# A change to a kernel

A Trainium2 kernel in Tile. Each change is traced through the code before it is run; then its result is given, and at the end why.

## The inputs

From the reference program:

~~~python
D_MODEL = 1024
BATCH = 1
SEQ = 512
DEPTH = 1
D_CONV = D_MODEL // 2
CONV_WIDTH = 31
GROUP_DIM = 64
N_HEADS = 8
N_KV_HEADS = 2
HEAD_DIM = 64
D_ATTN = N_HEADS * HEAD_DIM
D_KV = N_KV_HEADS * HEAD_DIM
WINDOW = 128
BLOCK = 128
D_IN = 2 * D_CONV + D_ATTN + 2 * D_KV
N_GROUPS = 4
EXPERTS_PER_GROUP = 8
N_EXPERTS = N_GROUPS * EXPERTS_PER_GROUP
TOP_K = 2
D_EXPERT = D_MODEL // 4
ALPHA = (2.0 * DEPTH) ** 0.25
BETA = (8.0 * DEPTH) ** -0.25
EPS = 1e-5
NEG_INF = -1e30
kernel_name = "hymba_conformer_swa_sink_hmoe_deepnorm_adaln"
_drawn_inputs = setup_inputs
def setup_inputs(seed: int = 0) -> dict:
    key = jax.random.key(seed)
    ks = jax.random.split(key, 32)
    L, D = DEPTH, D_MODEL
    nrm = lambda k, shp, s: jax.random.normal(k, shp, jnp.float32) * s
    col_scale = jnp.concatenate([
        jnp.full((2 * D_CONV,), BETA), jnp.ones((D_ATTN + D_KV,)), jnp.full((D_KV,), BETA)])
    return {
        "x": nrm(ks[0], (BATCH, SEQ, D), 1.0),
        "c": nrm(ks[1], (BATCH, D), 1.0),
        "w_ada": nrm(ks[2], (L, D, 6 * D), 0.5 * D ** -0.5),
        "b_ada": nrm(ks[3], (L, 6 * D), 0.02),
        "w_in": nrm(ks[4], (L, D, D_IN), D ** -0.5) * col_scale,
        "b_in": nrm(ks[5], (L, D_IN), 0.02),
        "conv_w": nrm(ks[6], (L, CONV_WIDTH, D_CONV), CONV_WIDTH ** -0.5),
        "conv_b": nrm(ks[7], (L, D_CONV), 0.02),
        "conv_ln_g": 1.0 + nrm(ks[8], (L, D_CONV), 0.02),
        "conv_ln_b": nrm(ks[9], (L, D_CONV), 0.02),
        "conv_out_g": 1.0 + nrm(ks[10], (L, D_CONV), 0.02),
        "sinks": nrm(ks[11], (L, N_HEADS), 0.5),
        "attn_out_g": 1.0 + nrm(ks[12], (L, D_ATTN), 0.02),
        "w_out": nrm(ks[13], (L, D_CONV + D_ATTN, D), (D_CONV + D_ATTN) ** -0.5 * BETA),
        "b_out": nrm(ks[14], (L, D), 0.02),
        "ln1_g": 1.0 + nrm(ks[15], (L, D), 0.02),
        "ln1_b": nrm(ks[16], (L, D), 0.02),
        "w_router_group": nrm(ks[17], (L, D, N_GROUPS), D ** -0.5),
        "b_router_group": nrm(ks[18], (L, N_GROUPS), 0.01),
        "w_router_expert": nrm(ks[19], (L, D, N_EXPERTS), D ** -0.5),
        "b_router_expert": nrm(ks[20], (L, N_EXPERTS), 0.01),
        "w_gate": nrm(ks[21], (L, N_EXPERTS, D, D_EXPERT), D ** -0.5 * BETA),
        "w_up": nrm(ks[22], (L, N_EXPERTS, D, D_EXPERT), D ** -0.5 * BETA),
        "w_down": nrm(ks[23], (L, N_EXPERTS, D_EXPERT, D), D_EXPERT ** -0.5 * BETA),
        "ln2_g": 1.0 + nrm(ks[24], (L, D), 0.02),
        "ln2_b": nrm(ks[25], (L, D), 0.02),
    }
def setup_inputs(seed=0):
    import zlib
    import numpy as np
    out = dict(_drawn_inputs(seed))
    spreads = {}
    factors = {'b_ada': 4.806,
     'b_in': 5.545,
     'conv_b': 7.882,
     'conv_ln_g': 8.0,
     'conv_ln_b': 8.0,
     'conv_out_g': 8.0,
     'sinks': 8.0,
     'attn_out_g': 8.0,
     'b_out': 8.0,
     'ln1_g': 2.848,
     'ln1_b': 2.85,
     'w_router_group': 4.556,
     'b_router_group': 8.0,
     'w_router_expert': 4.519,
     'b_router_expert': 8.0,
     'w_gate': 4.15,
     'w_up': 3.991,
     'w_down': 4.012,
     'ln2_g': 2.859,
     'ln2_b': 2.806}
    for name, (base, spread) in spreads.items():
        noise = np.random.default_rng([zlib.crc32(name.encode()), seed]).standard_normal(out[name].shape)
        drawn = base * np.exp(spread * noise) if base else spread * noise
        out[name] = __import__('jax').numpy.asarray(drawn.astype(out[name].dtype))
    for name, factor in factors.items():
        out[name] = (out[name] * factor).astype(out[name].dtype)
    return out
~~~

## The kernel

This version passes the check below. Parts that the changes do not touch are left out, as marked.

~~~python
from contextlib import ExitStack
import concourse.bass as bass
import concourse.tile as tile
from concourse import mybir
from concourse.masks import make_identity
from concourse._compat import with_exitstack
F32 = mybir.dt.float32
F32R = mybir.dt.float32r
BF = mybir.dt.bfloat16
I32 = mybir.dt.int32
U32 = mybir.dt.uint32
AF = mybir.ActivationFunctionType
ALU = mybir.AluOpType
ET = mybir.EngineType
AX = mybir.AxisListType
P = 128
SEQ = 512
D = 1024
NB = 4
KD = 8
NE = 32
FE = 256
DC = 512
TAPS = 31
# ... lines 25 to 29 left out
def hymba_block(ctx, tc, x, c, w_ada, b_ada, w_in, b_in, conv_w, conv_b, conv_ln_g, conv_ln_b,
                conv_out_g, sinks, attn_out_g, w_out, b_out, ln1_g, ln1_b, w_rg, b_rg, w_re, b_re,
                w_gate, w_up, w_down, ln2_g, ln2_b, out, dbg=None):
    nc = tc.nc
    x, out = x[0], out[0]
    w_ada, b_ada, w_in, w_out = w_ada[0], b_ada[0], w_in[0], w_out[0]
    w_gate, w_up, w_down = w_gate[0], w_up[0], w_down[0]
# ... lines 37 to 42 stand in the diff
    ps = pool("ps", space=bass.MemoryType.PSUM)
    mid = ExitStack()
    pm_ = mid.enter_context(tc.tile_pool(name="mid", bufs=1))
    p1 = ExitStack()
# ... lines 47 to 64 stand in the diff
    def stage_rows(key, src, n):
        r = nrow[0]
        rows[key] = r
        nrow[0] += n
        S.dma_start(stg[r:r + n, :], src)
    stage_rows("c", c[0].rearrange("(k p) -> k p", p=P), 8)
    xacc = cst.tile([P, NB, D], F32, name="xacc")
    for b in range(NB):
        nc.sync.dma_start(xacc[:, b, :], x[b * P:(b + 1) * P, :])
    stage_rows("bu", b_in[0, 0:1024].rearrange("(k p) -> k p", p=P), 8)
    stage_rows("bkv", b_in[0, 1536:1792].rearrange("(k p) -> k p", p=P), 2)
    stage_rows("cb", conv_b[0].rearrange("(k p) -> k p", p=P), 4)
    stage_rows("cg", conv_ln_g[0].rearrange("(k p) -> k p", p=P), 4)
    stage_rows("cbb", conv_ln_b[0].rearrange("(k p) -> k p", p=P), 4)
    stage_rows("cog", conv_out_g[0].rearrange("(k p) -> k p", p=P), 4)
    stage_rows("bo", b_out[0].rearrange("(k p) -> k p", p=P), 8)
    for key, src in (("bq", b_in[0, 1024:1536]), ("ag", attn_out_g[0])):
        r = nrow[0]
        rows[key] = r
        nrow[0] += 4
# ... lines 85 to 91 stand in the diff
    brb = cst.tile([P, 36], F32, name="brb")
    S.dma_start(brb[:, 0:4], bcast(b_rg[0], P))
    S.dma_start(brb[:, 4:36], bcast(b_re[0], P))
    wr = cst.tile([P, KD, 36], F32, name="wr")
    S.dma_start(wr[:, :, 0:4], w_rg[0].rearrange("(p k) g -> p k g", k=KD))
    S.dma_start(wr[:, :, 4:36], w_re[0].rearrange("(p k) g -> p k g", k=KD))
    l1g = cst.tile([P, KD], F32, name="l1g")
    S.dma_start(l1g, ln1_g[0].rearrange("(p k) -> p k", k=KD))
    l1b = cst.tile([P, KD], F32, name="l1b")
    S.dma_start(l1b, ln1_b[0].rearrange("(p k) -> p k", k=KD))
    ident = cst.tile([P, P], F32, name="ident")
    make_identity(nc, ident)
    identb = cst.tile([P, P], BF, name="identb")
    G.tensor_copy(identb, ident)
    bd = cst.tile([P, P], F32, name="bd")
    V.memset(bd, 0.0)
    V.memset(bd[0:64, 0:64], 1.0 / 64)
    V.memset(bd[64:128, 64:128], 1.0 / 64)
    on512 = cst.tile([P, P], F32, name="on512")
    V.memset(on512, 1.0 / DC)
    onesb = cst.tile([P, P], BF, name="onesb")
    V.memset(onesb, 1.0)
# ... lines 114 to 120 stand in the diff
    G.affine_select(out=maskf[:, 128:256], in_=maskf[:, 128:256], pattern=[[-1, P]],
                    compare_op=ALU.is_ge, fill=BIGN, base=0, channel_multiplier=1)
    maskb = cst.tile([P, 256], BF, name="maskb")
    G.tensor_copy(maskb, maskf)
    iota1 = cst.tile([P, 512], F32, name="iota1")
    G.iota(iota1, pattern=[[1, 512]], base=1, channel_multiplier=0, allow_small_or_imprecise_dtypes=True)
    tokc = cst.tile([P, NB], F32, name="tokc")
    G.iota(tokc, pattern=[[P, NB]], base=1, channel_multiplier=1, allow_small_or_imprecise_dtypes=True)
    epst = cst.tile([P, 1], F32, name="epst")
    V.memset(epst, EPS)
    mhalf = cst.tile([P, 1], F32, name="mhalf")
    V.memset(mhalf, -0.5)
    tp = pstp("tp_stg")
    T.transpose(tp[:, :P], stg, ident)
    col = cst.tile([P, P], F32, name="col")
    V.tensor_copy(col, tp[:, :P])
    def C(key, i=0):
        r = rows[key] + i
        return col[:, r:r + 1]
    sil = cst.tile([P, KD], F32, name="sil")
    S.activation(sil, col[:, 0:KD], AF.Silu)
    crep = cst.tile([P, KD, 32], F32, name="crep")
    V.tensor_copy(crep, sil[:, :, None].to_broadcast([P, KD, 32]))
    cw = cst.tile([P, NB, 32], F32, name="cw")
    tp = pstp("tp_cw")
    for g in range(4):
        T.transpose(tp[:, g * 32:g * 32 + TAPS], cws[:, g * P:(g + 1) * P], ident[:TAPS, :TAPS])
    V.tensor_copy(cw[:, :, 0:TAPS], tp[:, :P].rearrange("p (g t) -> p g t", t=32)[:, :, 0:TAPS])
    xT = ph.tile([P, KD, SEQ], F32, tag="b16", name="xT", bufs=1)
    for k in range(KD):
        tp = pstp("tp_x")
        for b in range(NB):
# ... lines 153 to 162 stand in the diff
            for j in range(4):
                T.matmul(acc[j * 32:(j + 1) * 32, :], crep[:, k, :], ck[:, j * 512:(j + 1) * 512],
                         start=k == 0, stop=k == KD - 1, tile_position=(0, j * 32))
            if k < KD - 1:
                yield None
        V.tensor_add(ms, acc, ms)
        yield ms
    def to_col(ms):
        tp = pstp("tp_ms")
        for q in range(4):
            T.transpose(tp[:, q * P:(q + 1) * P], ms[:, q * P:(q + 1) * P], ident)
        return tp.rearrange("p (q j r) -> p j q r", q=4, j=4)[:, :, :, 0]
    ms = list(ada(0))[-1]
    mc = to_col(ms)
    sh1 = cst.tile([P, KD], F32, name="sh1")
    sc1 = cst.tile([P, KD], F32, name="sc1")
    V.tensor_copy(sh1.rearrange("p (j q) -> p j q", j=2), mc[:, 0:2, :])
# ... lines 180 to 214 stand in the diff
    Bc = cst.tile([P, KD], F32, name="Bc")
    flat = modd.rearrange("s j n -> s (j n)")
    def later():
        for ms in ada(1):
# ... lines 219 to 233 stand in the diff
        V.tensor_add(Bc, Bc, sh2)
        Bb = w4("Bb").rearrange("p (k t) -> p k t", k=KD)
        V.tensor_copy(Bb, Bc[:, :, None].to_broadcast([P, KD, P]))
        pl = pstp("tp_rb")
        for k in range(KD):
            T.matmul(pl[:, 0:36], Bb[:, k, :], wr[:, k, :], start=k == 0, stop=k == KD - 1)
        V.tensor_add(brb, brb, pl[:, 0:36])
        V.tensor_mul(wr, wr, Gc[:, :, None].to_broadcast([P, KD, 36]))
    lat = later()
    def step(n):
        for _ in range(n):
            next(lat, None)
# ... lines 246 to 292 stand in the diff
        S.activation(rt, rt, AF.Exp, scale=-0.5)
# ... lines 294 to 398 stand in the diff
    for b in range(NB):
        V.scalar_tensor_tensor(xacc[:, b, :], xacc[:, b, :], ALPHA, row["bo"], op0=ALU.mult, op1=ALU.add)
    wo = []
    for o in range(4):
        ck = chunk(f"wo{o}").rearrange("p (k c) -> p k c", k=2)
        if o < 2:
            nc.sync.dma_start(ck, w_out[o * 256:(o + 1) * 256, :].rearrange("(k p) c -> p k c", p=P))
        else:
            wv = w_out[512:1024, :].rearrange("(s j c) n -> s c j n", s=2, j=4)
# ... lines 408 to 435 stand in the diff
        G.tensor_tensor(rst, ve, mhalf, op=ALU.pow)
        nmr = small("nmr", 1)
        V.scalar_tensor_tensor(nmr, mv[:, 0:1], -1.0, rst, op0=ALU.mult, op1=ALU.mult)
# ... lines 439 to 454 stand in the diff
        lg = small("lg", 36)
        V.tensor_add(lg, pl[:, 0:36], brb)
        V.tensor_copy(gtl[:, 0:4], lg[:, 0:4])
        g8 = small("g8", 8)
        V.max(out=g8, in_=gtl)
        gi = small("gi", 8, U32)
        V.max_index(gi, g8, gtl)
        gf = small("gf", 1)
        V.tensor_copy(gf, gi[:, 0:1])
        ng = small("ng", 1)
# ... lines 465 to 476 left out
        V.max(out=e8, in_=em)
# ... lines 478 to 484 left out
        es2 = small("es2", 1)
        S.activation(ee, e8[:, 0:2], AF.Exp, bias=ne, accum_out=es2)
        den = small("den", 1)
        V.tensor_mul(den, es2, gs)
        rden = small("rden", 1)
        V.reciprocal(rden, den)
        w2 = small("w2", 2)
        V.tensor_scalar(w2, ee, rden, None, op0=ALU.mult)
        E = small("E", 64)
        for k in range(2):
# ... lines 495 to 500 stand in the diff
                     skip_group_check=True)
        rk = small("rk", 2)
        rscr = small("rscr", 32)
        for k in range(2):
            V.scalar_tensor_tensor(rscr, E[:, k * 32:(k + 1) * 32], 1.0, prk[:, b * 32:(b + 1) * 32],
                                   op0=ALU.mult, op1=ALU.mult, accum_out=rk[:, k:k + 1])
        for k in range(2):
            Ek = E[:, k * 32:(k + 1) * 32]
            L = ph.tile([P, P], F32R, tag="L", name="L", bufs=2)
            V.tensor_scalar(L[:, 0:32], Ek, tokc[:, b:b + 1], None, op0=ALU.mult)
            V.tensor_scalar(L[:, 32:64], Ek, w2[:, k:k + 1], None, op0=ALU.mult)
# ... lines 512 to 520 stand in the diff
    V.tensor_copy(cnt, prk[:, 256:288])
    tab = cst.tile([P, 544], F32, name="tab")
    V.memset(tab[:, 512:544], 0.0)
    V.tensor_copy(tab[:, 0:512], ptab)
    NS = 8 + 4 * 32
    tk = cst.tile([P, NS], F32, name="tk")
    gt = cst.tile([P, NS], F32, name="gt")
    psl = pstp("tp_sl")
    idv = ident.rearrange("p (a j q) -> p a j q", a=4, j=4)
    for j in range(4):
        T.matmul(psl[j * 32:(j + 1) * 32, 0:32], tab[:, 0:32], idv[:, :, j, :], start=True, stop=True,
                 tile_position=(0, j * 32))
    bsl = cst.tile([P, 32], F32, name="bsl")
    V.tensor_copy(bsl, psl[:, 0:32])
    V.tensor_copy(tk[:, 0:8], bsl[:, 0:8])
    V.tensor_add(gt[:, 0:8], bsl[:, 8:16], bsl[:, 16:24])
# ... lines 537 to 543 stand in the diff
    ixa = cst.tile([P, NS], F32, name="ixa")
    V.tensor_scalar(ixa, tk, 0.0, NOSLOT, op0=ALU.is_equal, op1=ALU.mult)
    idx = cst.tile([P, NS], I32, name="idx")
    V.scalar_tensor_tensor(idx, tk, -1.0, ixa, op0=ALU.add, op1=ALU.add)
    if "xhd" in dbg:
        nc.sync.dma_start(dbg["xhd"], xhd)
        nc.sync.dma_start(dbg["x1d"].rearrange("(b p) n -> p b n", p=P), xacc)
        nc.sync.dma_start(dbg["tk"], tk)
        nc.sync.dma_start(dbg["gt"], gt)
        nc.sync.dma_start(dbg["cnt"], cnt)
# ... lines 554 to 560 stand in the diff
        G.memset(t, 0.0)
# ... lines 562 to 587 stand in the diff
                             bounds_check=SEQ - 1, oob_is_err=False)
    def to_xt(xg, nm):
        xt = mo.tile([P, KD, P], F32, tag="xt" + nm, name="xt" + nm, bufs=1)
        for hf in range(2):
            tp = pstp("tp_g")
            for q in range(4):
                T.transpose(tp[:, q * P:(q + 1) * P], xg[:, (4 * hf + q) * P:(4 * hf + q + 1) * P], ident)
            for q in range(4):
                k = 4 * hf + q
                if q % 2:
                    V.tensor_scalar(xt[:, k, :], tp[:, q * P:(q + 1) * P], Gc[:, k:k + 1], Bc[:, k:k + 1],
                                    op0=ALU.mult, op1=ALU.add)
                else:
                    S.activation(xt[:, k, :], tp[:, q * P:(q + 1) * P], AF.Identity, bias=Bc[:, k:k + 1],
# ... lines 602 to 608 stand in the diff
                         start=k == 0, stop=k == KD - 1, tile_position=(0, c0))
        sg = mo.tile([P, FE], F32, tag="sg", name="sg" + nm, bufs=2)
        S.activation(sg, gu[:, 0:FE], AF.Silu)
        a = mo.tile([P, FE], F32, tag="a", name="a" + nm, bufs=2)
        V.tensor_mul(a, sg, gu[:, FE:2 * FE])
        return a
    def down(slot, a, parts, nm):
        oh = mo.tile([P, SEQ], F32R, tag="oh" + nm, name="oh" + nm, bufs=1)
        V.tensor_scalar(oh, iota1, tk[:, slot:slot + 1], None, op0=ALU.is_equal)
        tp = pstp("tp_a")
        for q in range(2):
            T.transpose(tp[:, q * P:(q + 1) * P], a[:, q * P:(q + 1) * P], ident)
        at = mo.tile([P, 2, P], F32, tag="at", name="at" + nm, bufs=2)
        V.tensor_copy(at.rearrange("p k t -> p (k t)"), tp[:, 0:256])
        yh = mo.tile([P, D], F32R, tag="yh" + nm, name="yh" + nm, bufs=1)
# ... lines 624 to 630 stand in the diff
                             tile_position=(0, c0))
            yg = mo.tile([P, 512], F32, tag="yg", name="yg", bufs=2)
            V.scalar_tensor_tensor(yg, py, gt[:, slot:slot + 1], g2r[:, fs], op0=ALU.mult, op1=ALU.mult)
            S.activation(yh[:, fs], yg, AF.Copy)
            V.tensor_sub(yl[:, fs], yg, yh[:, fs].bitcast(F32))
        return oh, yh, yl
    def combine(oh, yh, yl):
# ... lines 638 to 654 stand in the diff
            gather(8 + e, xgb[2 + j])
        if q < 7:
            gather(q + 1, xgb[(q + 1) % 2])
        a = gate_up(xt, parts, "b")
        if pend:
# ... lines 660 to 666 stand in the diff
                               skip_runtime_bounds_check_because="counts of 512 tokens")
            def more(i, j=j, e=e, n=n):
                with tc.If(n > 32 + P * i):
# ... lines 670 to 672 left out
                    ax = gate_up(to_xt(xgb[2 + j], "x"), [(0, P, w[e])], "x")
                    combine(*down(slot, ax, [(0, P, w[e])], "x"))
# ... lines 675 to 680 stand in the diff
        S.dma_start(rows2[:, i, :], bcast(src, P))
    for b in range(NB):
        t = xacc[:, b, :]
        st = mo.tile([P, 12], F32, tag="stf", name="stf", bufs=2)
        for hf in range(2):
            V.bn_stats(st[:, hf * 6:(hf + 1) * 6], t[:, hf * 512:(hf + 1) * 512])
        mv = mo.tile([P, 2], F32, tag="mvf", name="mvf", bufs=2)
        V.bn_aggr(mv, st)
        ve = mo.tile([P, 1], F32, tag="vef", name="vef", bufs=2)
        V.tensor_scalar(ve, mv[:, 1:2], EPS, None, op0=ALU.add)
        rst = mo.tile([P, 1], F32, tag="rstf", name="rstf", bufs=2)
        G.tensor_tensor(rst, ve, mhalf, op=ALU.pow)
        nmr = mo.tile([P, 1], F32, tag="nmrf", name="nmrf", bufs=2)
        V.scalar_tensor_tensor(nmr, mv[:, 0:1], -1.0, rst, op0=ALU.mult, op1=ALU.mult)
        S.activation(t, t, AF.Identity, bias=nmr, scale=rst)
        V.tensor_mul(t, t, rows2[:, 0, :])
        V.tensor_add(t, t, rows2[:, 1, :])
# ... lines 698 to 705 stand in the diff
_OUTS = [((1, 512, 1024), 'float32')]
def kernel(**inputs):
# ... lines 708 to 712 left out
    for name in _INS:
        a = _np.ascontiguousarray(inputs[name])
        arrays[f"in_{name}_dram"] = a
        args.append(nc.dram_tensor(f"in_{name}_dram", a.shape, mybir.dt.from_np(a.dtype), kind="ExternalInput").ap())
    for i, (shape, dtype) in enumerate(_OUTS):
        dt = mybir.dt.from_np(_np.dtype(dtype))
        args.append(nc.dram_tensor(f"out_{i}_dram", shape, dt, kind="ExternalOutput").ap())
# ... lines 720 to 723 left out
~~~

## The check

Each version is built for the chip and then run in the instruction-level simulator with its race detector on. The run must end, and the outputs must be finite and agree with the reference within bounds. A version can fail by a data race, a semaphore race, a deadlock, NaN or inf, wrong values, a read of memory that it has not written, or a refusal by the build. The simulator fills memory that was never written with NaN and refuses most reads of bytes that still belong to an earlier tile. Tile gives a tile its slot at its first write; tiles of one tag take their slots in the order in which the code first writes them, while other ready work may be reordered; a deadlock over slots is found when the kernel is built.

## Change 1, to the kernel above

~~~diff
--- before.py
+++ after.py
@@ -37,6 +37,7 @@
     dbg = dbg or {}
     def pool(name, bufs=1, **kw):
         return ctx.enter_context(tc.tile_pool(name=name, bufs=bufs, **kw))
+    ctx.enter_context(tc.manual_schedule())
     cst = pool("cst")
     ringA = pool("ringA", NRA)
     dram = pool("dram", space=bass.MemoryType.DRAM)
@@ -47,18 +48,22 @@
     ph = p1.enter_context(tc.tile_pool(name="ph", bufs=1, side="right"))
     inp = ExitStack()
     pi = inp.enter_context(tc.tile_pool(name="inp", bufs=1, side="right"))
-    def psmm(name):
-        return ps.tile([P, 512], F32, tag="mm", name=name, bufs=6)
+    def psA(name):
+        return ps.tile([P, 512], F32, tag="A", name=name, bufs=4)
+    def psB(name):
+        return ps.tile([P, 512], F32, tag="B", name=name, bufs=2)
     def pstp(name):
         return ps.tile([P, 512], F32, tag="tp", name=name, bufs=2)
     def w4(name, dt=F32):
         return ph.tile([P, D], dt, tag="w4", name=name, bufs=4)
+    def k2(name, dt=F32):
+        return ph.tile([P, 512], dt, tag="k2", name=name, bufs=3)
     def bcast(ap, n):
         return bass.AP(tensor=ap.tensor, offset=ap.offset, ap=[[0, n]] + [list(a) for a in ap.ap])
     V, S, T, G = nc.vector, nc.scalar, nc.tensor, nc.gpsimd
     def chunk(name):
         return ringA.tile([P, 2048], F32, tag="ck", name=name)
-    stg = ph.tile([P, P], F32, name="stg")
+    stg = k2("stg")[:, 0:P]
     V.memset(stg, 0.0)
     rows = {}
     nrow = [0]
@@ -85,7 +90,7 @@
         sv = src.rearrange("(s j c) -> s j c", s=2, j=4)
         for s in range(2):
             S.dma_start(stg[r:r + 4, s * 64:(s + 1) * 64], sv[s])
-    cws = ph.tile([TAPS, DC], F32, name="cws")
+    cws = k2("cws")[0:TAPS, :]
     S.dma_start(cws, conv_w[0])
     sinkb = cst.tile([P, 8], F32, name="sinkb")
     S.dma_start(sinkb, bcast(sinks[0], P))
@@ -114,7 +119,7 @@
     triu = cst.tile([P, P], BF, name="triu")
     G.affine_select(out=triu, in_=onesb, pattern=[[1, P]], compare_op=ALU.is_gt, fill=0.0,
                     base=0, channel_multiplier=-1)
-    maskf = ph.tile([P, 256], F32, name="maskf")
+    maskf = k2("maskf")[:, 0:256]
     V.memset(maskf, 0.0)
     G.affine_select(out=maskf[:, 0:128], in_=maskf[:, 0:128], pattern=[[1, P]],
                     compare_op=ALU.is_gt, fill=BIGN, base=0, channel_multiplier=-1)
@@ -153,10 +158,10 @@
             T.transpose(tp[:, b * P:(b + 1) * P], xacc[:, b, k * P:(k + 1) * P], ident)
         (V.tensor_copy if k % 2 else S.copy)(xT[:, k, :], tp)
     def ada(s):
-        acc = psmm(f"ada{s}")
-        ms = ph.tile([P, 512], F32, tag="ms", name=f"ms{s}", bufs=2)
+        acc = psB(f"ada{s}")
+        ms = k2(f"ms{s}")
         for j in range(4):
-            S.dma_start(ms[j * 32:(j + 1) * 32, :], bcast(b_ada[s * 2048 + j * 512:s * 2048 + (j + 1) * 512], 32))
+            (S if s == 0 else G).dma_start(ms[j * 32:(j + 1) * 32, :], bcast(b_ada[s * 2048 + j * 512:s * 2048 + (j + 1) * 512], 32))
         for k in range(KD):
             ck = chunk(f"wa{s}_{k}")
             nc.sync.dma_start(ck, w_ada[k * P:(k + 1) * P, s * 2048:(s + 1) * 2048])
@@ -180,35 +185,31 @@
     V.tensor_scalar(sc1.rearrange("p (j q) -> p j q", j=2), mc[:, 2:4, :], 1.0, None, op0=ALU.add)
     hh = pi.tile([P, KD, SEQ], F32R, name="hh")
     hl = pi.tile([P, KD, SEQ], F32R, name="hl")
-    for k in range(KD):
-        S.activation(hh[:, k, :], xT[:, k, :], AF.Identity, bias=sh1[:, k:k + 1], scale=sc1[:, k:k + 1])
-        V.tensor_scalar(xT[:, k, :], xT[:, k, :], sc1[:, k:k + 1], sh1[:, k:k + 1],
-                        op0=ALU.mult, op1=ALU.add)
-        V.tensor_sub(hl[:, k, :], xT[:, k, :], hh[:, k, :].bitcast(F32))
-    def split(srcs, nm):
-        hi = w4("whi" + nm, F32R).rearrange("p (k c) -> p k c", k=KD)
-        lo = w4("wlo" + nm, F32R).rearrange("p (k c) -> p k c", k=KD)
+    def make_h(ks):
+        for k in ks:
+            S.activation(hh[:, k, :], xT[:, k, :], AF.Identity, bias=sh1[:, k:k + 1], scale=sc1[:, k:k + 1])
+            V.tensor_scalar(xT[:, k, :], xT[:, k, :], sc1[:, k:k + 1], sh1[:, k:k + 1],
+                            op0=ALU.mult, op1=ALU.add)
+            V.tensor_sub(hl[:, k, :], xT[:, k, :], hh[:, k, :].bitcast(F32))
+    def load_in(name, c0, c1=None):
+        ck = chunk(name).rearrange("p (k c) -> p k c", k=KD)
+        if c1 is None:
+            nc.sync.dma_start(ck, w_in[:, c0:c0 + 256].rearrange("(k p) c -> p k c", p=P))
+        else:
+            for s, c in enumerate((c0, c1)):
+                nc.sync.dma_start(ck[:, :, s * P:(s + 1) * P], w_in[:, c:c + P].rearrange("(k p) c -> p k c", p=P))
+        return ck
+    def split(srcs, nm, halves=(0, 1), got=None):
+        hi, lo = got or [w4(n + nm, F32R).rearrange("p (k c) -> p k c", k=KD) for n in ("whi", "wlo")]
         w = P // len(srcs)
-        for a in range(2):
+        for a in halves:
             for i, src in enumerate(srcs):
                 ks, cs = slice(4 * a, 4 * a + 4), slice(i * w, (i + 1) * w)
                 S.activation(hi[:, ks, cs], src[:, ks, :], AF.Copy)
                 V.tensor_sub(lo[:, ks, cs], src[:, ks, :], hi[:, ks, cs].bitcast(F32))
         return hi, lo
-    def mm3(acc, hi, lo, ah, al, ks=range(KD)):
-        ks = list(ks)
-        for i, k in enumerate(ks):
-            T.matmul(acc, hi[:, k, :], ah(k), start=i == 0, stop=False)
-            T.matmul(acc, hi[:, k, :], al(k), start=False, stop=False)
-            T.matmul(acc, lo[:, k, :], ah(k), start=False, stop=i == len(ks) - 1)
-    def proj(srcs, nm):
-        hi, lo = split(srcs, nm)
-        acc = psmm(nm)
-        mm3(acc, hi, lo, lambda k: hh[:, k, :], lambda k: hl[:, k, :])
-        return acc
     modd = dram.tile([2, 4, 512], F32, name="modd")
     g1 = cst.tile([P, KD], F32, name="g1")
-    gbo = cst.tile([P, KD], F32, name="gbo")
     sh2 = cst.tile([P, KD], F32, name="sh2")
     sc2 = cst.tile([P, KD], F32, name="sc2")
     Gc = cst.tile([P, KD], F32, name="Gc")
@@ -219,15 +220,15 @@
             yield
         mc = to_col(ms)
         V.tensor_copy(g1.rearrange("p (j q) -> p j q", j=2), mc[:, 0:2, :])
-        V.tensor_mul(gbo, g1, col[:, rows["bo"]:rows["bo"] + 8])
         for j in range(4):
-            S.dma_start(modd[0, j:j + 1, :], ms[j * 32:j * 32 + 1, :])
+            G.dma_start(modd[0, j:j + 1, :], ms[j * 32:j * 32 + 1, :])
         for ms in ada(2):
             yield
         for j in range(4):
-            S.dma_start(modd[1, j:j + 1, :], ms[j * 32:j * 32 + 1, :])
-        S.dma_start(sh2, flat[0, 1024:2048].rearrange("(p k) -> p k", k=KD))
-        S.dma_start(sc2, flat[1, 0:1024].rearrange("(p k) -> p k", k=KD))
+            G.dma_start(modd[1, j:j + 1, :], ms[j * 32:j * 32 + 1, :])
+        G.dma_start(sh2, flat[0, 1024:2048].rearrange("(p k) -> p k", k=KD))
+        G.dma_start(sc2, flat[1, 0:1024].rearrange("(p k) -> p k", k=KD))
+    def router_weights():
         V.tensor_scalar(sc2, sc2, 1.0, None, op0=ALU.add)
         V.tensor_mul(Gc, l1g, sc2)
         V.tensor_mul(Bc, l1b, sc2)
@@ -246,47 +247,104 @@
     vp = pm_.tile([P, 4, 30 + SEQ], F32, name="vp")
     V.memset(vp[:, :, 0:30], 0.0)
     y = ph.tile([P, KD, SEQ], F32, tag="b16", name="y", bufs=1)
-    for g in range(4):
-        ck = chunk(f"wu{g}").rearrange("p (k c) -> p k c", k=KD)
-        for s in range(2):
-            nc.sync.dma_start(ck[:, :, s * P:(s + 1) * P],
-                              w_in[:, s * DC + g * P:s * DC + (g + 1) * P].rearrange("(k p) c -> p k c", p=P))
-        pa = proj([ck[:, :, 0:P]], "pa")
-        pb = proj([ck[:, :, P:2 * P]], "pb")
-        sg = pm_.tile([P, 512], F32, tag="sg", name="sg", bufs=2)
-        S.activation(sg, pb, AF.Sigmoid, bias=C("bu", 4 + g))
-        V.scalar_tensor_tensor(vp[:, g, 30:], pa, C("bu", g), sg, op0=ALU.add, op1=ALU.mult)
-        step(2)
     qT = y[:, 4:8, :]
     kz = pm_.tile([P, 2, SEQ], F32, name="kz")
-    V.memset(kz, 0.0)
+    G.memset(kz, 0.0)
     vt = pm_.tile([P, NB, P], F32, name="vt")
-    cq = []
-    for s in range(2):
-        ck = chunk(f"wq{s}").rearrange("p (k c) -> p k c", k=KD)
-        nc.sync.dma_start(ck, w_in[:, 1024 + s * 256:1024 + (s + 1) * 256].rearrange("(k p) c -> p k c", p=P))
-        cq.append(ck)
-        step(2)
+    vtaps, ptaps = [], []
+    def conv_group(g):
+        yps = []
+        def v0():
+            V.tensor_scalar(y[:, g, :], vp[:, g, 0:SEQ], cw[:, g, 0:1], C("cb", g), op0=ALU.mult, op1=ALU.add)
+        def v(j):
+            V.scalar_tensor_tensor(y[:, g, :], vp[:, g, j:j + SEQ], cw[:, g, j:j + 1], y[:, g, :],
+                                   op0=ALU.mult, op1=ALU.add)
+        def p0():
+            if g >= 2:
+                merges.pop(0)()
+            yps.append(pm_.tile([P, SEQ], F32, tag="yp", name="yp", bufs=2))
+            S.activation(yps[0], vp[:, g, 1:1 + SEQ], AF.Copy, scale=cw[:, g, 1:2])
+        def p(j):
+            t = pm_.tile([P, SEQ], F32, tag="yt", name="yt", bufs=2)
+            S.activation(t, vp[:, g, j:j + SEQ], AF.Copy, scale=cw[:, g, j:j + 1])
+            G.tensor_tensor(yps[0], yps[0], t, op=ALU.add)
+        vtaps.append(v0)
+        ptaps.append(p0)
+        for j in range(2, TAPS):
+            if j <= NPT:
+                ptaps.append(lambda j=j: p(j))
+            else:
+                vtaps.append(lambda j=j: v(j))
+        return lambda: V.tensor_add(y[:, g, :], y[:, g, :], yps[0])
+    merges = []
+    def fill(nv, np_):
+        for lst, n in ((vtaps, nv), (ptaps, np_)):
+            for _ in range(min(n, len(lst))):
+                lst.pop(0)()
+    units, cks = [], {}
+    def u_src(g, half):
+        if half == 0:
+            cks["u", g] = load_in(f"wu{g}", g * P, DC + g * P)
+        return [cks["u", g][:, :, half * P:(half + 1) * P]]
+    def q_src(j):
+        if j == 0:
+            for s in range(2):
+                cks["q", s] = load_in(f"wq{s}", 1024 + s * 256)
+        return [cks["q", s][:, :, j * 64:(j + 1) * 64] for s in range(2)]
+    def kv_src(half):
+        if half == 0:
+            cks["kv"] = load_in("wkv", 1536)
+        return [cks["kv"][:, :, half * P:(half + 1) * P]]
+    held = {}
+    def post_ua(g, acc):
+        held["ua"] = acc
+    def post_ub(g, acc):
+        sg = pm_.tile([P, 512], F32, tag="sg", name="sg", bufs=2)
+        S.activation(sg, acc, AF.Sigmoid, bias=C("bu", 4 + g))
+        V.scalar_tensor_tensor(vp[:, g, 30:], held["ua"], C("bu", g), sg, op0=ALU.add, op1=ALU.mult)
+        merges.append(conv_group(g))
+    def post_q(j, acc):
+        S.activation(qT[:, j, :], acc, AF.Identity, bias=C("bq", j))
+    def post_k(acc):
+        S.activation(kz[0:64, 0, :], acc[0:64, :], AF.Identity, bias=C("bkv", 0)[0:64])
+        S.activation(kz[64:128, 1, :], acc[64:128, :], AF.Identity, bias=C("bkv", 0)[64:128])
+    def post_v(acc):
+        vT = pm_.tile([P, 512], F32, tag="sg", name="vT", bufs=2)
+        S.activation(vT, acc, AF.Identity, bias=C("bkv", 1))
+        tp = pstp("tp_v")
+        for b in range(NB):
+            T.transpose(tp[:, b * P:(b + 1) * P], vT[:, b * P:(b + 1) * P], ident)
+        V.tensor_copy(vt.rearrange("p b c -> p (b c)"), tp)
+    for g in range(4):
+        units.append((f"u{g}a", lambda g=g: u_src(g, 0), lambda a, g=g: post_ua(g, a)))
+        units.append((f"u{g}b", lambda g=g: u_src(g, 1), lambda a, g=g: post_ub(g, a)))
     for j in range(4):
-        acc = proj([ck[:, :, j * 64:(j + 1) * 64] for ck in cq], f"pq{j}")
-        S.activation(qT[:, j, :], acc, AF.Identity, bias=C("bq", j))
-    ck = chunk("wkv").rearrange("p (k c) -> p k c", k=KD)
-    nc.sync.dma_start(ck, w_in[:, 1536:1792].rearrange("(k p) c -> p k c", p=P))
-    acc = proj([ck[:, :, 0:P]], "pk")
-    S.activation(kz[0:64, 0, :], acc[0:64, :], AF.Identity, bias=C("bkv", 0)[0:64])
-    S.activation(kz[64:128, 1, :], acc[64:128, :], AF.Identity, bias=C("bkv", 0)[64:128])
-    acc = proj([ck[:, :, P:2 * P]], "pvv")
-    vT = pm_.tile([P, 512], F32, tag="sg", name="vT", bufs=2)
-    S.activation(vT, acc, AF.Identity, bias=C("bkv", 1))
-    tp = pstp("tp_v")
-    for b in range(NB):
-        T.transpose(tp[:, b * P:(b + 1) * P], vT[:, b * P:(b + 1) * P], ident)
-    V.tensor_copy(vt.rearrange("p b c -> p (b c)"), tp)
+        units.append((f"q{j}", lambda j=j: q_src(j), lambda a, j=j: post_q(j, a)))
+    units.append(("k", lambda: kv_src(0), post_k))
+    units.append(("v", lambda: kv_src(1), post_v))
+    make_h(range(0, 4))
+    cur = split(units[0][1](), units[0][0])
+    make_h(range(4, 8))
+    for i, (nm, src, post) in enumerate(units):
+        nxt = split(units[i + 1][1](), units[i + 1][0]) if i + 1 < len(units) else None
+        acc = psA(nm)
+        hi, lo = cur
+        for k in range(KD):
+            T.matmul(acc, hi[:, k, :], hh[:, k, :], start=k == 0, stop=False)
+            T.matmul(acc, hi[:, k, :], hl[:, k, :], start=False, stop=False)
+            T.matmul(acc, lo[:, k, :], hh[:, k, :], start=False, stop=k == KD - 1)
+            if k == 3 and i:
+                step(1 if i < 12 else 3)
+        post(acc)
+        fill(5, 3)
+        cur = nxt
     step(16)
     inp.close()
     att = ExitStack()
     pa_ = att.enter_context(tc.tile_pool(name="att", bufs=1, side="right", reuse_waits="tile"))
     yA = qT
+    def exp_table():
+        S.preload_act_table_set("natural_log_exp_and_others")
     def rstd(pm, nm):
         rt = pa_.tile([P, 512], F32, tag="t2", name=nm, bufs=4)
         S.activation(rt, pm, AF.Ln, bias=epst)
@@ -294,105 +352,143 @@
         return rt
     sinkj = cst.tile([P, 8], F32, name="sinkj")
     V.tensor_copy(sinkj.rearrange("p (j s) -> p j s", s=2), sinkb.rearrange("p (s j) -> p j s", s=2))
-    for b in range(NB):
+    st_ = {}
+    def scores(b):
         k0 = 0 if b else 1
-        nk = 2 - k0
         lo_key = (b - 1 + k0) * P
-        ex = pa_.tile([P, 4, 2, 256], F32, tag="ex", name="ex", bufs=2)
-        mx = pa_.tile([P, 8], F32, tag="mx", name="mx", bufs=2)
         sp = []
         for j in range(4):
-            sc = psmm("sc").rearrange("p (s n) -> p s n", s=2)
-            for s in range(2):
-                T.matmul(sc[:, s, k0 * P:], identb, maskb[:, k0 * P:], start=s == 0, stop=False,
-                         skip_group_check=True)
+            sc = psA("sc").rearrange("p (s n) -> p s n", s=2)
+            mb = maskb[:, None, k0 * P:].to_broadcast([P, 2, 256 - k0 * P])
+            T.matmul(sc[:, :, k0 * P:], identb, mb, start=True, stop=False, skip_group_check=True)
             T.matmul(sc[:, :, k0 * P:], qT[:, j, b * P:(b + 1) * P], kz[:, :, lo_key:(b + 1) * P],
                      start=False, stop=True, skip_group_check=True)
-            V.tensor_reduce(mx[:, 2 * j:2 * j + 2], sc[:, :, k0 * P:], axis=AX.X, op=ALU.max)
             sp.append(sc)
-        m = pa_.tile([P, 8], F32, tag="m", name="m", bufs=2)
-        V.scalar_tensor_tensor(m, mx, 0.125, sinkj, op0=ALU.mult, op1=ALU.max)
+        st_[b] = sp
+    def soft(b):
+        k0 = 0 if b else 1
+        sp = st_[b]
+        ex = pa_.tile([P, 4, 2, 256], F32, tag="ex", name="ex", bufs=2)
         nm = pa_.tile([P, 8], F32, tag="nm", name="nm", bufs=2)
-        V.tensor_scalar(nm, m, -1.0, None, op0=ALU.mult)
         es = pa_.tile([P, 8], F32, tag="es", name="es", bufs=2)
-        V.tensor_sub(es, sinkj, m)
-        S.activation(es, es, AF.Exp)
         rs = pa_.tile([P, 8], F32, tag="rs", name="rs", bufs=2)
-        for j in range(4):
-            for s in range(2):
-                i = 2 * j + s
-                S.activation(ex[:, j, s, k0 * P:], sp[j][:, s, k0 * P:], AF.Exp, bias=nm[:, i:i + 1], scale=0.125,
-                             accum_out=rs[:, i:i + 1])
-        V.tensor_add(rs, rs, es)
-        V.reciprocal(rs, rs)
-        for j in range(4):
-            for s in range(2):
-                i = 2 * j + s
-                V.tensor_scalar(ex[:, j, s, k0 * P:], ex[:, j, s, k0 * P:], rs[:, i:i + 1], None, op0=ALU.mult)
-        po = psmm("po")
+        for h in range(2):
+            hs = slice(4 * h, 4 * h + 4)
+            for j in (2 * h, 2 * h + 1):
+                V.tensor_reduce(nm[:, 2 * j:2 * j + 2], sp[j][:, :, k0 * P:], axis=AX.X, op=ALU.max)
+            V.scalar_tensor_tensor(nm[:, hs], nm[:, hs], 0.125, sinkj[:, hs], op0=ALU.mult, op1=ALU.max)
+            V.tensor_sub(es[:, hs], sinkj[:, hs], nm[:, hs])
+            V.tensor_scalar(nm[:, hs], nm[:, hs], -1.0, None, op0=ALU.mult)
+            for j in (2 * h, 2 * h + 1):
+                for s in range(2):
+                    i = 2 * j + s
+                    S.activation(ex[:, j, s, k0 * P:], sp[j][:, s, k0 * P:], AF.Exp, bias=nm[:, i:i + 1],
+                                 scale=0.125, accum_out=rs[:, i:i + 1])
+            S.activation(es[:, hs], es[:, hs], AF.Exp)
+        for h in range(2):
+            hs = slice(4 * h, 4 * h + 4)
+            V.tensor_add(rs[:, hs], rs[:, hs], es[:, hs])
+            V.reciprocal(rs[:, hs], rs[:, hs])
+            for j in (2 * h, 2 * h + 1):
+                for s in range(2):
+                    i = 2 * j + s
+                    V.tensor_scalar(ex[:, j, s, k0 * P:], ex[:, j, s, k0 * P:], rs[:, i:i + 1], None, op0=ALU.mult)
+        st_[b] = ex
+    def values(b):
+        k0 = 0 if b else 1
+        ex = st_[b]
+        pts = {}
         for kt in range(k0, 2):
             for s in range(2):
                 tp = pstp("tp_p")
                 for j in range(4):
                     T.transpose(tp[:, j * P:(j + 1) * P], ex[:, j, s, kt * P:(kt + 1) * P], ident)
-                pT = pa_.tile([P, 512], F32, tag="pT", name="pT", bufs=2)
-                S.copy(pT, tp)
-                T.matmul(po[s * 64:(s + 1) * 64, :], vt[:, b - 1 + kt, s * 64:(s + 1) * 64], pT,
+                pT = pa_.tile([P, 512], F32, tag="pT", name="pT", bufs=4)
+                (V.tensor_copy if s else S.copy)(pT, tp)
+                pts[kt, s] = pT
+        po = psB("po")
+        for kt in range(k0, 2):
+            for s in range(2):
+                T.matmul(po[s * 64:(s + 1) * 64, :], vt[:, b - 1 + kt, s * 64:(s + 1) * 64], pts[kt, s],
                          start=kt == k0, stop=kt == 1, tile_position=(0, s * 64))
         sq = pa_.tile([P, 512], F32, tag="t2", name="sqa", bufs=4)
         S.activation(sq, po, AF.Square)
-        pm = psmm("pm")
+        st_[b] = po, sq
+    def att_rms(b):
+        po, sq = st_[b]
+        pm = psB("pm")
         T.matmul(pm, bd, sq, start=True, stop=True)
         rt = rstd(pm, "rta")
         V.tensor_mul(yA[:, :, b * P:(b + 1) * P], po.rearrange("p (j t) -> p j t", j=4),
                      rt.rearrange("p (j t) -> p j t", j=4))
+    def conv_ln():
+        pm = psB("lnm")
+        for g in range(4):
+            T.matmul(pm, on512, y[:, g, :], start=g == 0, stop=g == 3)
+        sqs = []
+        for g in range(4):
+            V.tensor_sub(y[:, g, :], y[:, g, :], pm)
+            sq = vp[:, g, 0:512]
+            S.activation(sq, y[:, g, :], AF.Square)
+            sqs.append(sq)
+        return sqs
+    def conv_ln2(sqs):
+        pv = psB("lnv")
+        for g in range(4):
+            T.matmul(pv, on512, sqs[g], start=g == 0, stop=g == 3)
+        rc = rstd(pv, "rc")
+        for g in range(4):
+            V.tensor_mul(y[:, g, :], y[:, g, :], rc)
+        for g in range(4):
+            S.activation(y[:, g, :], y[:, g, :], AF.Silu, bias=C("cbb", g), scale=C("cg", g))
+    def conv_rms():
+        for g in range(4):
+            sq = pa_.tile([P, 512], F32, tag="t2", name="sqr", bufs=4)
+            S.activation(sq, y[:, g, :], AF.Square)
+            pm = psB("rm")
+            T.matmul(pm, bd, sq, start=True, stop=True)
+            rt = rstd(pm, "rtr")
+            V.scalar_tensor_tensor(y[:, g, :], y[:, g, :], C("cog", g), rt, op0=ALU.mult, op1=ALU.mult)
+    exp_table()
+    scores(0)
+    fill(8, 8)
+    soft(0)
+    scores(1)
+    values(0)
+    fill(8, 8)
+    soft(1)
+    att_rms(0)
+    fill(99, 99)
+    for m in merges:
+        m()
+    scores(2)
+    values(1)
+    soft(2)
+    att_rms(1)
+    router_weights()
+    sqs = conv_ln()
+    scores(3)
+    values(2)
+    soft(3)
+    att_rms(2)
+    conv_ln2(sqs)
+    exp_table()
+    values(3)
+    att_rms(3)
+    conv_rms()
     for j in range(4):
         V.tensor_scalar(yA[:, j, :], yA[:, j, :], C("ag", j), None, op0=ALU.mult)
-    for g in range(4):
-        V.tensor_scalar(y[:, g, :], vp[:, g, 0:SEQ], cw[:, g, 0:1], C("cb", g), op0=ALU.mult, op1=ALU.add)
-        yp = pm_.tile([P, SEQ], F32, tag="yp", name="yp", bufs=1)
-        S.activation(yp, vp[:, g, 1:1 + SEQ], AF.Copy, scale=cw[:, g, 1:2])
-        for j in range(2, TAPS):
-            if j <= NPT:
-                t = pm_.tile([P, SEQ], F32, tag="yt", name="yt", bufs=2)
-                S.activation(t, vp[:, g, j:j + SEQ], AF.Copy, scale=cw[:, g, j:j + 1])
-                G.tensor_tensor(yp, yp, t, op=ALU.add)
-            else:
-                V.scalar_tensor_tensor(y[:, g, :], vp[:, g, j:j + SEQ], cw[:, g, j:j + 1], y[:, g, :],
-                                       op0=ALU.mult, op1=ALU.add)
-        V.tensor_add(y[:, g, :], y[:, g, :], yp)
-    pm = psmm("lnm")
-    for g in range(4):
-        T.matmul(pm, on512, y[:, g, :], start=g == 0, stop=g == 3)
-    pv = psmm("lnv")
-    for g in range(4):
-        V.tensor_sub(y[:, g, :], y[:, g, :], pm)
-        sq = pa_.tile([P, 512], F32, tag="t2", name="sqc", bufs=4)
-        S.activation(sq, y[:, g, :], AF.Square)
-        T.matmul(pv, on512, sq, start=g == 0, stop=g == 3)
-    rc = rstd(pv, "rc")
-    for g in range(4):
-        V.tensor_mul(y[:, g, :], y[:, g, :], rc)
-    for g in range(4):
-        S.activation(y[:, g, :], y[:, g, :], AF.Silu, bias=C("cbb", g), scale=C("cg", g))
-    for g in range(4):
-        sq = pa_.tile([P, 512], F32, tag="t2", name="sqr", bufs=4)
-        S.activation(sq, y[:, g, :], AF.Square)
-        pm = psmm("rm")
-        T.matmul(pm, bd, sq, start=True, stop=True)
-        rt = rstd(pm, "rtr")
-        V.scalar_tensor_tensor(y[:, g, :], y[:, g, :], C("cog", g), rt, op0=ALU.mult, op1=ALU.mult)
     if "yc" in dbg:
         nc.sync.dma_start(dbg["yc"], y)
     mid.close()
+    att.close()
     ringB = pool("ringB", NRB, reuse_waits="tile")
-    att.close()
     rws = ExitStack()
     pr = rws.enter_context(tc.tile_pool(name="rows", bufs=1, side="right", reuse_waits="tile"))
     row = {}
     for nm_, src in (("g1", flat[0, 0:1024]), ("bo", b_out[0]), ("lg", ln1_g[0]), ("lb", ln1_b[0])):
         row[nm_] = pr.tile([P, D], F32, name="r" + nm_)
-        S.dma_start(row[nm_], bcast(src, P))
+        G.dma_start(row[nm_], bcast(src, P))
     G.tensor_tensor(row["bo"], row["bo"], row["g1"], op=ALU.mult)
     G.tensor_scalar(row["lg"], row["lg"], ALPHA, None, op0=ALU.mult)
     G.tensor_scalar(row["lb"], row["lb"], ALPHA, None, op0=ALU.mult)
@@ -408,28 +504,58 @@
             for s in range(2):
                 nc.sync.dma_start(ck[s * 64:(s + 1) * 64], wv[s][:, 2 * (o - 2):2 * (o - 1), :])
         wo += [ck[:, 0, :], ck[:, 1, :]]
+    seq = [ringA] * 4 + [ringB] * NRB + [ringA] * (NRA - 4)
+    NR = len(seq)
+    nck = [0]
+    W = {}
+    def echunk(name):
+        r = seq[nck[0] % NR]
+        nck[0] += 1
+        return r.tile([P, 2048], F32, tag="ck", name=name)
+    def load_gu(e, a):
+        t = echunk(f"gu{e}_{a}").rearrange("p (m k f) -> p m k f", m=2, k=4)
+        for m, w in enumerate((w_gate, w_up)):
+            nc.sync.dma_start(t[:, m], w[e].rearrange("(p k) f -> p k f", k=KD)[:, 4 * a:4 * a + 4, :])
+        W[e, a] = t
+    def load_dn(e):
+        t = echunk(f"dn{e}").rearrange("p (k n) -> p k n", k=2)
+        nc.sync.dma_start(t, w_down[e].rearrange("(k p) n -> p k n", p=P))
+        W[e, 2] = t
+    loads = []
+    for q in range(8):
+        es = [8 * j + q for j in range(4)]
+        loads += [lambda e=e, a=a: load_gu(e, a) for e in es for a in range(2)]
+        loads += [lambda e=e: load_dn(e) for e in es]
+    def emit_loads(upto):
+        while loads and nck[0] < upto:
+            loads.pop(0)()
+    emit_loads(NR)
     xhd = dram.tile([SEQ, D], F32, name="xhd")
-    ptab = ps.tile([P, 512], F32, tag="mm", name="ptab", bufs=6)
-    prk = ps.tile([P, 512], F32, tag="mm", name="prk", bufs=6)
+    ptab = psB("ptab")
+    prk = psB("prk")
     Aall = cst.tile([P, NB, 36], BF, name="Aall")
     gtl = cst.tile([P, 8], F32, name="gtl")
     V.memset(gtl, -3e38)
     def small(nm, n, dt=F32):
         return ph.tile([P, n], dt, tag="s_" + nm, name=nm, bufs=2)
-    for b in range(NB):
-        t = xacc[:, b, :]
-        st = small("st", 12)
-        for hf in range(2):
+    sx = {}
+    def oproj(b, hf):
+            t = xacc[:, b, :]
+            if hf == 0:
+                sx[b, "st"] = small("st", 12)
+            st = sx[b, "st"]
             fs = slice(hf * 512, (hf + 1) * 512)
-            po = psmm("po")
+            po = psA("po")
             for i, k in enumerate([4, 5, 6, 7, 0, 1, 2, 3]):
                 T.matmul(po, y[:, k, b * P:(b + 1) * P], wo[k][:, fs], start=i == 0, stop=i == KD - 1)
-            tm = ph.tile([P, 512], F32, tag="tm", name="tm", bufs=2)
+            tm = k2("tm")
             V.tensor_mul(tm, po, row["g1"][:, fs])
             V.tensor_add(t[:, fs], t[:, fs], tm)
             V.bn_stats(st[:, hf * 6:(hf + 1) * 6], t[:, fs])
+    def norm1(b):
+        t = xacc[:, b, :]
         mv = small("mv", 2)
-        V.bn_aggr(mv, st)
+        V.bn_aggr(mv, sx[b, "st"])
         ve = small("ve", 1)
         V.tensor_scalar(ve, mv[:, 1:2], EPS, None, op0=ALU.add)
         rst = small("rst", 1)
@@ -439,16 +565,22 @@
         xh = w4("xh")
         xhv = xh.rearrange("t (k p) -> t p k", p=P)
         S.activation(xhv, t.rearrange("t (p k) -> t p k", k=KD), AF.Identity, bias=nmr, scale=rst)
-        nc.sync.dma_start(xhd[b * P:(b + 1) * P, :], xh)
+        S.dma_start(xhd[b * P:(b + 1) * P, :], xh)
         tv = t.rearrange("t (p k) -> t p k", k=KD)
         G.tensor_tensor(tv, xhv, row["lg"].rearrange("t (p k) -> t p k", k=KD), op=ALU.mult)
         G.tensor_tensor(t, t, row["lb"], op=ALU.add)
+        sx[b, "xh"] = xh
+    def xh_t(b):
+        xh = sx[b, "xh"]
         xhT = w4("xhT").rearrange("p (k t) -> p k t", k=KD)
         for hf in range(2):
             tp = pstp("tp_h")
             for q in range(4):
                 T.transpose(tp[:, q * P:(q + 1) * P], xh[:, (4 * hf + q) * P:(4 * hf + q + 1) * P], ident)
             (V.tensor_copy if hf else S.copy)(xhT[:, 4 * hf:4 * hf + 4, :].rearrange("p k t -> p (k t)"), tp)
+        sx[b, "xhT"] = xhT
+    def route(b):
+        xhT = sx[b, "xhT"]
         pl = pstp("tp_l")
         for k in range(KD):
             T.matmul(pl[:, 0:36], xhT[:, k, :], wr[:, k, :], start=k == 0, stop=k == KD - 1)
@@ -495,6 +627,9 @@
             V.tensor_scalar(E[:, k * 32:(k + 1) * 32], iota1[:, 0:32], -1.0, ef[:, k:k + 1],
                             op0=ALU.add, op1=ALU.is_equal)
         V.tensor_add(Aall[:, b, 0:32], E[:, 0:32], E[:, 32:64])
+        sx[b, "E"], sx[b, "w2"] = E, w2
+    def table(b):
+        E, w2 = sx[b, "E"], sx[b, "w2"]
         T.matmul(prk[:, b * 32:(b + 1) * 32], triu, Aall[:, b, 0:32], start=True, stop=b == 0, skip_group_check=True)
         for bb in range(b):
             T.matmul(prk[:, b * 32:(b + 1) * 32], onesb, Aall[:, bb, 0:32], start=False, stop=bb == b - 1,
@@ -512,9 +647,23 @@
             V.scalar_tensor_tensor(L[:, 64:96], Ek, w2[:, k:k + 1], L[:, 32:64].bitcast(F32),
                                    op0=ALU.mult, op1=ALU.subtract)
             V.tensor_copy(L[:, 96:128], Ek)
-            R = ph.tile([P, 512], F32R, tag="R", name="R", bufs=2)
+            R = k2("R", F32R)
             V.tensor_scalar(R, iota1, -1.0, rk[:, k:k + 1], op0=ALU.add, op1=ALU.is_equal)
             T.matmul(ptab, L, R, start=b == 0 and k == 0, stop=b == NB - 1 and k == 1, skip_group_check=True)
+    for b in range(NB):
+        oproj(b, 0)
+        if b > 1:
+            table(b - 2)
+        if b:
+            xh_t(b - 1)
+        oproj(b, 1)
+        norm1(b)
+        if b:
+            route(b - 1)
+    table(2)
+    xh_t(3)
+    route(3)
+    table(3)
     for b in range(NB):
         T.matmul(prk[:, 256:288], onesb, Aall[:, b, 0:32], start=b == 0, stop=b == NB - 1, skip_group_check=True)
     cnt = cst.tile([P, 32], I32, name="cnt")
@@ -537,7 +686,7 @@
     psx = pstp("tp_sx")
     for j in range(4):
         T.transpose(psx[:, j * P:(j + 1) * P], tab[:, 32 + j * P:32 + (j + 1) * P], ident)
-    xsl = ph.tile([P, 4, 4, 32], F32, name="xsl")
+    xsl = k2("xsl").rearrange("p (j a e) -> p j a e", j=4, a=4)
     V.tensor_copy(xsl.rearrange("p j a e -> p (j a e)"), psx)
     V.tensor_copy(tk[:, 8:NS].rearrange("p (j e) -> p j e", j=4), xsl[:, :, 0, :])
     V.tensor_add(gt[:, 8:NS].rearrange("p (j e) -> p j e", j=4), xsl[:, :, 1, :], xsl[:, :, 2, :])
@@ -554,7 +703,6 @@
     rws.close()
     p1.close()
     mo = pool("mo", side="right", reuse_waits="tile")
-    ringC = pool("ringC", NRC, side="right", reuse_waits="tile")
     xgb = []
     for i in range(6):
         t = mo.tile([P, D], F32, name=f"xg{i}")
@@ -562,26 +710,6 @@
         xgb.append(t)
     g2r = mo.tile([P, D], F32, name="g2r")
     S.dma_start(g2r, bcast(flat[1, 1024:2048], P))
-    nck = [0]
-    def echunk(name):
-        n = nck[0] % (NRA + NRB + NRC)
-        nck[0] += 1
-        r = ringA if n < NRA else ringB if n < NRA + NRB else ringC
-        return r.tile([P, 2048], F32, tag="ck", name=name)
-    def load_quad(q):
-        es = [8 * j + q for j in range(4)]
-        W = {}
-        for e in es:
-            for a in range(2):
-                t = echunk(f"gu{e}_{a}").rearrange("p (m k f) -> p m k f", m=2, k=4)
-                for m, w in enumerate((w_gate, w_up)):
-                    nc.sync.dma_start(t[:, m], w[e].rearrange("(p k) f -> p k f", k=KD)[:, 4 * a:4 * a + 4, :])
-                W[e, a] = t
-        for e in es:
-            t = echunk(f"dn{e}").rearrange("p (k n) -> p k n", k=2)
-            nc.sync.dma_start(t, w_down[e].rearrange("(k p) n -> p k n", p=P))
-            W[e, 2] = t
-        return es, W
     def gather(slot, t):
         G.indirect_dma_start(out=t, out_offset=None, in_=xhd,
                              in_offset=bass.IndirectOffsetOnAxis(ap=idx[:, slot:slot + 1], axis=0),
@@ -602,7 +730,7 @@
                                  scale=Gc[:, k:k + 1])
         return xt
     def gate_up(xt, parts, nm):
-        gu = psmm("gu")
+        gu = psA("gu")
         for k in range(KD):
             for c0, m, w in parts:
                 T.matmul(gu[c0:c0 + m, :], xt[:, k, c0:c0 + m], w[k // 4][:, :, k % 4, :],
@@ -624,7 +752,7 @@
         yl = mo.tile([P, D], F32R, tag="yl" + nm, name="yl" + nm, bufs=1)
         for n in range(2):
             fs = slice(n * 512, (n + 1) * 512)
-            py = psmm("py")
+            py = psA("py")
             for k in range(2):
                 for c0, m, w in parts:
                     T.matmul(py[c0:c0 + m, :], at[:, k, c0:c0 + m], w[2][:, k, fs], start=k == 0, stop=k == 1,
@@ -638,17 +766,16 @@
         for n in range(2):
             fs = slice(n * 512, (n + 1) * 512)
             for b in range(NB):
-                pc = psmm("pc")
+                pc = psB("pc")
                 T.matmul(pc, oh[:, b * P:(b + 1) * P], yh[:, fs], start=True, stop=False)
                 T.matmul(pc, oh[:, b * P:(b + 1) * P], yl[:, fs], start=False, stop=True)
                 V.tensor_add(xacc[:, b, fs], xacc[:, b, fs], pc)
     ENG = [ET.PE, ET.Activation, ET.DVE, ET.Pool]
-    quads = [load_quad(0)]
     gather(0, xgb[0])
     xt = to_xt(xgb[0], "b")
     pend = None
     for q in range(8):
-        es, W = quads[q]
+        es = [8 * j + q for j in range(4)]
         w = {e: [W[e, i] for i in range(3)] for e in es}
         parts = [(j * 32, 32, w[e]) for j, e in enumerate(es)]
         for j, e in enumerate(es):
@@ -660,7 +787,6 @@
             combine(*pend)
         pend = down(q, a, parts, "b")
         if q < 7:
-            quads.append(load_quad(q + 1))
             xt = to_xt(xgb[(q + 1) % 2], "b")
         for j, e in enumerate(es):
             n = nc.values_load(cnt[0:1, e:e + 1], min_val=0, max_val=SEQ, engines=ENG,
@@ -675,6 +801,7 @@
                     if i < 3:
                         more(i + 1)
             more(0)
+            emit_loads(12 * q + (2 * j + 2 if j < 3 else 12) + NR)
     combine(*pend)
     rows2 = echunk("rw").rearrange("p (a n) -> p a n", a=2)
     for i, src in enumerate((ln2_g[0], ln2_b[0])):
@@ -698,8 +825,7 @@
         nc.sync.dma_start(out[b * P:(b + 1) * P, :], t)
 NPT = 13
 NRA = 8
-NRB = 3
-NRC = 2
+NRB = 6
 _INS = ['x', 'c', 'w_ada', 'b_ada', 'w_in', 'b_in', 'conv_w', 'conv_b', 'conv_ln_g', 'conv_ln_b',
         'conv_out_g', 'sinks', 'attn_out_g', 'w_out', 'b_out', 'ln1_g', 'ln1_b', 'w_router_group',
         'b_router_group', 'w_router_expert', 'b_router_expert', 'w_gate', 'w_up', 'w_down', 'ln2_g', 'ln2_b']
~~~

### Trace

1. Hunks in order.
- `tc.manual_schedule()` is added.
- PSUM tag mm(6) becomes A(4) and B(2). Tag k2, 3 slots of 2048 B, takes stg, cws, maskf, ms0-2, tm, R, xsl.
- `ada` accumulates in B; ms1/ms2, modd, sh2 and sc2 DMAs move to GpSimd; `router_weights` is split off; gbo is removed.
- The projection becomes 14 pipelined units on w4 and A, with conv taps interleaved; yp gets 2 slots.
- Attention is split into phases; one mask matmul with a broadcast operand; pT gets 4 slots; squares go to vp; table preloads.
- ringB grows to 6, ringC goes, att closes before ringB opens; the row DMAs move to GpSimd.
- Expert loads start early over 14 slots; routing is pipelined; the xhd store moves to ScalarE.

2. Method. The Trainium skill does not describe `manual_schedule` or `preload_act_table_set`. Outside `tc.If` blocks, if every slot's previous users stand earlier in the code than its next first write, code order is itself a schedule without a cycle. Each tag is tested that way. PSUM: 4+2+2 = 8 banks.

3. k2. stg, cws and maskf fill the three slots. ms0 follows the transpose of stg, ms1 the cws transposes, ms2 `G.tensor_copy(maskb, maskf)`. Is an unwritten part read? stg is set on `[:, 0:P]` and read there; cws is used on `[0:TAPS]`; four DMAs of 32 partitions cover ms. Each tm and R is consumed within its own function.

4. Units. y shares b16 with xT; the last xT read is `make_h(range(4, 8))`, ahead of the first y write at i=1. On w4, cur and nxt hold 4 slots; the split of unit i+1 takes the slots of unit i-1, whose matmuls are already issued. `held["ua"]` keeps one A slot for one more unit. Steps: 11 for i=1..11, 6 for i=12,13, total 17; `later` has 16 yields, and the 17th step issues the sh2/sc2 DMAs. ada matmuls and `tp_ms` land inside an open A group but in other banks, and the Trainium skill's page "PSUM — Partial Sum Buffer" limits a start flag's clearing to its own bank. ringA holds at most a few live chunks of 8.

5. Taps. Per group: ptaps 1+12 = 13, vtaps 1+17 = 18, together 31 = TAPS. `fill(5, 3)` works from i=1: after i, 5i and 3i taps are issued, 65 and 39 at i=13, never beyond what is queued (i=2: 10 of 18, 6 of 13). Could a merge precede the overwriting v0, or miss a p tap? p0 of g=2 is entry 26, issued at i=9; it pops merge 0, with all 13 p taps of g=0 and v0 issued. That merge frees the yp slot just before the new write. p0 of g=3 is entry 39, in the first `fill(8, 8)`; it pops merge 1, whose v0 came at i=4. Merges 2 and 3 run after `fill(99, 99)`.

6. Attention slots. `scores(b+1)` needs four A slots, released by the Exp activations of `soft(b)`, earlier each time. B order: po0, pm0, po1, pm1, lnm, po2, pm2, lnv, po3, pm3, rm; lnm is read out inside `conv_ln`, lnv inside `rstd`; at most po and pm live together. pT needs 4 for b≥1 and has 4. `att_rms(b)` overwrites qT columns of block b after `scores(b)`. `sq = vp[:, g, 0:512]` is written after every tap is issued, on a tracked tile.

7. Mask matmul. One `start=True` matmul writes both halves, 512 columns (256 for b=0), and the score matmul addresses the same columns, so it accumulates. `mb` has step 0 in a free dim; partitions still come from dim 0, as the page "SBUF — State Buffer" requires. On a zero step in a moving operand the Trainium skill does not say; this stays an open risk. In `soft`, es is formed before nm is negated, matching the old arithmetic; nm, es and rs are written per half before they are read.

8. Early expert loads. seq is A×4, B×6, A×4. wo holds four ringA slots, so loads 0-3 find free ones and loads 10-13 wait for `oproj(3, 1)`, blocking the sync queue. Does routing need that queue? `S.dma_start(xhd[...], xh)` and `G.dma_start(row[nm_], ...)` take it off, and wo is issued ahead. No cycle.

9. MoE ring. Load n takes a freed slot of the ring of load n-14. q=0: j=0 emits 14,15 over 0,1 (gate/up of the first expert, last read in its `more`); j=1 16,17; j=2 18,19; j=3 20..25. Quad q+1 needs indices up to 12q+23 < 12q+26, so every `W` key exists. At q=6 the list ends at 96; rows2 takes seq[12], ringA, over load 82 of quad 6. Lines 670-672 are left out.

10. Routing. ptab and prk hold both B slots; oproj uses A, and no B request comes before the cnt and tab copies. w4 order: xh0, xhT0, xh1, xhT1, xh2 over xh0, read by `xh_t(0)` earlier. E and w2 (2 slots): `table(b-2)` precedes `route(b-1)`. Each prk group is contiguous and read before the next start. wr and brb are finished by `router_weights`, after the step-17 DMAs.

11. Space per partition, MoE phase, padded to 32 B. cst: xacc 16384, tab 2176, iota1 2048, four 544 = 2176, wr 1152, crep 1024, six 512 = 3072, three 256 = 768, Aall 288, brb 160, cnt and bsl 256, sixteen 32 = 512; total 30016. Rings 14×8192 = 114688. mo: 24576+4096+8192+2048+2048+4096+2048+16384+4096+384 = 67968. Sum 212672 against about 208 KiB: under 200 B spare. Earlier phases: about 198,000 B with inp or att, about 203,600 B with rows.

12. Reuse. The left side ends at 144704 B, and att reaches down to about 137,500 B, so ringB overlaps old att and inp bytes. `att.close()` now precedes `pool("ringB", NRB, reuse_waits="tile")`, which is the line that orders those DMAs.

13. Weighing. No printed line gives a certain fault. Possible ones, first met first: a build refusal (margin under 200 B, zero-step operand, the two new calls), then a race on ringB's reused bytes. The riskiest new access is the early ringB load, closed by `reuse_waits="tile"` after `att.close()`. The forecast is a pass.

Verdict before the run: it passes the check (chance of passing: 62 in 100).

### Result

The version passed the check.

## Why change 1 passed

A near version deadlocked:

~~~text
DeadlockException: Deadlock detected!
Tile sqa_1455 (needed by I-1456, InstActivation from kernel.py::415) is waiting for a slot of tag 't2' of pool 'att' (bufs=4); all of that tag's slots are held by sqc_1399, sqc_1402, sqc_1405, sqc_1408.
If the tiles on a line above must be live at the same time, raise bufs= for their tag or give some of them another tag.
  line 846, in kernel: with tile.TileContext(nc) as tc:
~~~

From that version to this one:

~~~diff
--- before.py
+++ after.py
@@ -429,5 +429,5 @@
         for g in range(4):
             V.tensor_sub(y[:, g, :], y[:, g, :], pm)
-            sq = pa_.tile([P, 512], F32, tag="t2", name="sqc", bufs=4)
+            sq = vp[:, g, 0:512]
             S.activation(sq, y[:, g, :], AF.Square)
             sqs.append(sq)
~~~

The tight place is tag t2, `bufs=4`. `conv_ln` returns four squares that stay live until the `lnv` matmuls in `conv_ln2(sqs)`. Between the two calls stand `scores(3)`, `values(2)`, `soft(3)` and `att_rms(2)`, and `values(2)` asks for a t2 tile, `sqa`, while `att_rms(2)` asks for another in `rstd`.

The rule comes from the code and the message. A slot is freed only after the last access to its tile, here its last reader. In the near version the four `sqc` tiles took all four slots, and the message names them: sqc_1399, sqc_1402, sqc_1405 and sqc_1408 hold the tag while sqa_1455 waits. This is the `sqa` of `values(2)`, the first t2 tile that the code writes after the four `sqc`. The `pm` matmul of `att_rms(2)` needs its Square, and the `lnv` matmuls that would free the `sqc` slots cannot go first: `lnv` shares tag B with that `pm` and is first written after it. Tile found the cycle while building, so no program existed.

`sq = vp[:, g, 0:512]` removes the cycle: the squares take no t2 slot, so between the two calls t2 holds only `sqa` and `rta`. The columns of vp are free, because by `fill(99, 99)` every tap has been issued, and 512 fits in 30 + 512 = 542 columns. The kernel before the change was safe because each `sqc` was read by the matmul on the next line.

The trace in hindsight. One statement is false: step 2 says that each tag is tested, and tag t2 was not. Step 2 set the deciding test, and step 6 checked the vp line, but only for its order after the taps. It never counted tag t2, so it did not see that this line prevents a deadlock. Step 11's sums recount to 30016, 114688, 67968 and 212672, all from printed tiles, but the margin of under 200 B rests on an approximate limit; the figures for the earlier phases and step 12's address for att also rest on guessed sizes of small `ph` tiles in left-out lines. Step 9 rested on left-out lines in `more`. The pass settles, for the build and the simulator only, the space, the zero-step mask operand, the two new calls and ringB's reuse; behaviour on a chip is not run.

To carry over. When a change splits a phase so that tiles are produced in one function and read in a later one, count for every tag the tiles held across the gap plus the most that must be live at the same time among those first written inside it, and compare with `bufs`.
